# A change to a kernel

A Trainium2 kernel in raw Bass. Each change is traced through the code before it is run; then its result is given, and at the end why.

## The inputs

From the reference program:

~~~python
D_MODEL = 1024
BATCH = 1
SEQ = 512
DEPTH = 2
N_MIXERS = 2
N_POOL_GROUPS = 4
POOL_GROUP = D_MODEL // N_POOL_GROUPS
POOL_WINDOWS = (2, 4, 8, 16)
N_HEADS = 16
QK_NOPE = 64
QK_ROPE = 32
V_HEAD = 64
Q_LORA = D_MODEL // 4
KV_LORA = D_MODEL // 8
ROPE_THETA = 10000.0
D_FF = 11 * D_MODEL // 4
Q_BLOCK = 128
EPS = 1e-6
N_MOD = 9
N_POOL_LAYERS = (DEPTH + 1) // 2
N_MLA_LAYERS = DEPTH // 2
ATTN_SCALE = (QK_NOPE + QK_ROPE) ** -0.5
HEAD_DIM = 64
SB_HEADS = 8
SB_WIDTH = SB_HEADS * HEAD_DIM
NSA_HEADS = 8
NSA_KV_HEADS = 2
NSA_GROUP = NSA_HEADS // NSA_KV_HEADS
NSA_WIDTH = NSA_HEADS * HEAD_DIM
NSA_KV_WIDTH = NSA_KV_HEADS * HEAD_DIM
NSA_BRANCHES = 3
CMP_LEN = 32
CMP_STRIDE = 16
CMP_HIDDEN = 256
SEL_BLOCK = 64
SEL_TOP_N = 8
WINDOW = 512
NORM_EPS = 1e-6
FORCED_BONUS = 1e4
NEG_INF = -1e30
N_IN = 4 * SB_WIDTH + NSA_WIDTH + 6 * NSA_KV_WIDTH + NSA_BRANCHES * NSA_HEADS + NSA_WIDTH + 2 * D_MODEL
_drawn_inputs = setup_inputs
def setup_inputs(seed=0):
    out = dict(first_inputs(seed))
    for name, value in second_inputs(seed + 1).items():
        if name != "x":
            out[name + "_2"] = value
    return out
def setup_inputs(seed=0):
    import zlib
    import numpy as np
    out = dict(_drawn_inputs(seed))
    spreads = {}
    factors = {'pool_b': 3.956,
     'mla_q_norm': 6.183,
     'norm_g_2': 8.0,
     'q_norm_g_2': 8.0,
     'k_norm_g_2': 8.0,
     'cmp_pe_2': 8.0,
     'cmp_b1_2': 8.0}
    for name, (base, spread) in spreads.items():
        noise = np.random.default_rng([zlib.crc32(name.encode()), seed]).standard_normal(out[name].shape)
        drawn = base * np.exp(spread * noise) if base else spread * noise
        out[name] = __import__('jax').numpy.asarray(drawn.astype(out[name].dtype))
    for name, factor in factors.items():
        out[name] = (out[name] * factor).astype(out[name].dtype)
    return out
~~~

## The kernel

This version passes the check below. Parts that the changes do not touch are left out, as marked.

~~~python
from contextlib import ExitStack
import numpy as np
import concourse.bass as bass
from concourse import mybir
ALU = mybir.AluOpType
ACT = mybir.ActivationFunctionType
AXX = mybir.AxisListType.X
F32 = mybir.dt.float32
F32R = mybir.dt.float32r
I32 = mybir.dt.int32
P = 128
D = 1024
S = 512
# ... lines 14 to 30 left out
        self.sem, self.values, self.planned, self.given = sem, {}, 0, 0
# ... lines 32 to 39 left out
    def at(self, label):
        return self.values[label]
    def give(self, instruction, label):
        self.given += 1
        assert self.values[label] == self.given, (label, self.values[label], self.given)
        instruction.then_inc(self.sem, 1)
# ... lines 46 to 50 left out
        self.tile, self.sem, self.count, self.free = tile, sem, 0, None
# ... lines 52 to 54 left out
class Chain:
    def __init__(self, engine, sem):
        self.engine, self.sem, self.n = engine, sem, 0
    def link(self, instruction):
        instruction.then_inc(self.sem, 1)
        self.n += 1
    def sync(self):
        self.engine.wait_ge(self.sem, self.n)
# ... lines 63 to 67 left out
        self.at, self.n = {}, 0
    def add(self, name, n):
        self.at[name] = self.n
# ... lines 71 to 81 left out
def kernel_program(nc, stream, ada, xT, params, consts, constsr, pool_band, mla_rope, rope_cst,
                   pos, w2, held, out, NU):
    col = param_columns()
    with ExitStack() as ctx:
        top = [(nc.sbuf_base + 63) // 64 * 64]
        def at(name, shape, dt=F32):
            size = 4 * int(np.prod(shape[1:]))
            made = nc.alloc_sbuf_tensor_at(name, shape, dt, offset=top[0])
            top[0] += (size + 31) // 32 * 32
            return made
        x_base = top[0]
        X = at("X", [P, NC, S])
        keys_hi = nc.alloc_sbuf_tensor_at("keys_hi", [P, 2, 2, S], F32R, offset=x_base)
        keys_lo = nc.alloc_sbuf_tensor_at("keys_lo", [P, 2, 2, S], F32R, offset=x_base + 16 * S)
# ... lines 96 to 106 left out
        tb = at("tb", [P, 2, S])
# ... lines 108 to 178 left out
        psum = ctx.enter_context(nc.psum_tensor("psum", [P, 8, S], F32))
# ... lines 180 to 205 left out
        spread = Signal(sem("spread"))
# ... lines 207 to 209 left out
        scaled = Signal(sem("scaled"))
        part_hi = Signal(sem("part_hi"))
        h_ready = Signal(sem("h_ready"))
# ... lines 213 to 372 left out
        def low_gpsimd(pool, u):
            pool.wait_ge(hi_ready, u + 1)
            pool.tensor_tensor(w_lo[:, u % RING], source[u][0], w_hi[:, u % RING].bitcast(F32),
                               ALU.subtract).then_inc(lo_ready, 1)
# ... lines 377 to 385 left out
        def three_passes(pe, dst, weights, moving, first=True, last=True, skip=False):
            n, total = 0, 3 * len(weights)
            for wi, mi in ((0, 0), (1, 0), (0, 1)):
                for w, m in zip(weights, moving):
                    mm = pe.matmul(dst, w[wi], m[mi], start=(first and n == 0),
                                   stop=(last and n == total - 1), skip_group_check=skip)
                    n += 1
            return mm
# ... lines 394 to 401 left out
        def dense_first(pe, L, u, g, units, lag=4):
            for k in range(NC + lag):
                if k < NC:
                    pe.wait_ge(h_ready.sem, h_ready.at((L, k)))
# ... lines 406 to 446 left out
        def full_act(act, L, sources):
            for c, (src, wait) in enumerate(sources):
# ... lines 449 to 466 left out
        def pre_act(act, L, shift=None, between=None):
            for c in range(NC):
                act.wait_ge(scaled.sem, scaled.at((L, c)))
# ... lines 470 to 479 left out
        def scale_dve(dve, L, c, columns):
            if c >= 2:
                dve.wait_ge(h_ready.sem, h_ready.at((L, c - 2)))
# ... lines 483 to 500 left out
        def pre_dve(dve, L, columns, shift=None):
# ... lines 502 to 507 left out
        def post_chunk_act(act, L, n, g, y, scale=1.0 / 32, bias=0.0):
# ... lines 509 to 680 left out
        def ada_rows(dve, j, acc, ks):
            for k in ks:
# ... lines 683 to 685 left out
                src = ada_raw[:, k % 2]
# ... lines 687 to 1091 left out
        def pool_pe(pe, L):
            u, g = own[L, "u"], own[L, "g"]
            for group in range(4):
# ... lines 1095 to 1097 left out
                pe.wait_ge(h_ready.sem, h_ready.at((L, 2 * group + 1)))
# ... lines 1099 to 1110 left out
            pe.wait_ge(h_ready.sem, h_ready.at((L, "band")))
            for c in range(NC):
# ... lines 1113 to 1117 left out
                for t in range(4):
# ... lines 1119 to 1121 left out
                    for z in (z_hi, z_lo):
                        mm = pe.matmul(bank(g + c)[:, q0:q1], z[:, t, feat],
                                       band_hi[:, kind, c // 2, b0:b0 + q1 - q0],
                                       start=(t == 0 and z is z_hi), stop=(t == 3 and z is z_lo),
                                       skip_group_check=True)
# ... lines 1127 to 1133 left out
        def pool_act(act, L, before):
# ... lines 1135 to 1147 left out
            act.wait_ge(scaled.sem, scaled.at((L, "columns")))
# ... lines 1149 to 1180 left out
        def softmax_pe(pe, L, A, extra):
            last = 4 * A["tasks"]
# ... lines 1183 to 1218 left out
        def values_pe(pe, L, A, t, passes):
            g, first, final, dst = A["group"](t)
# ... lines 1221 to 1234 left out
        def softmax_act(act, L, A, extra):
            last = 4 * A["tasks"]
            def hi(k):
                t, i = divmod(k, 4)
                act.wait_ge(turned.sem, turned.at((L, k)))
# ... lines 1240 to 1247 left out
            for k in range(last):
# ... lines 1249 to 1251 left out
                if k >= 2:
                    act.wait_ge(turned.sem, turned.at((L, k - 2)))
# ... lines 1254 to 1262 left out
        def softmax_dve(dve, order, L, A, extra):
            last = 4 * A["tasks"]
# ... lines 1265 to 1306 left out
        turned = Signal(sem("turned"))
# ... lines 1308 to 1451 left out
        ROPE_ROWS = {0: (64, 64), 1: (32, 32), 2: (96, 64), 3: (0, 32)}
        def mla_extra(L):
# ... lines 1454 to 1473 left out
            def high(act, kind, p):
# ... lines 1475 to 1477 left out
                if kind == "q":
                    for t in (2 * p, 2 * p + 1):
                        src, to = ROPE_ROWS[t % 4]
                        for a, b in ((qt_hi, qr_hi), (qt_lo, qr_lo)):
                            act.dma_start(a[to:to + 32, t % 4].bitcast(F32), b[src:src + 32, t // 4].bitcast(F32)).then_inc(rope_moved[p % 2], 16)
# ... lines 1483 to 1540 left out
        def mla_pe(pe, L):
# ... lines 1542 to 1554 left out
            pe.wait_ge(h_ready.sem, h_ready.at((L, "cq", 1)))
# ... lines 1556 to 1562 left out
            for r in range(4):
                pe.wait_ge(evac.sem, evac.at(("g", g + r)))
                if r:
                    pe.wait_ge(scaled.sem, scaled.at((L, "rot", r - 2 if r >= 2 else "k")))
# ... lines 1567 to 1570 left out
            pe.wait_ge(h_ready.sem, h_ready.at((L, "rot", 3)))
# ... lines 1572 to 1583 left out
        def split_value_act(act, label, src, hi, factor=1.0):
            act.wait_ge(scaled.sem, scaled.at(label))
            part_hi.give(act.activation(hi, src, ACT.Copy, scale=factor), label)
        def split_value_dve(dve, label, src, hi, lo):
            dve.wait_ge(part_hi.sem, part_hi.at(label))
            h_ready.give(dve.tensor_tensor(lo, src, hi.bitcast(F32), ALU.subtract), label)
        def mla_act(act, order, L):
            u, g = own[L, "u"], own[L, "g"]
            def zeros(c):
                tile = (qt_hi, qt_lo, kt_hi, kt_lo)[c // 2]
                rows, first = ((slice(96, 128), 0), (slice(0, 32), 1))[c % 2]
                act.activation(tile[rows, first:4:2], ones[rows, 0:1].unsqueeze(2).broadcast_to((32, 2, S)), ACT.Copy, scale=0.0)
            pre_act(act, L, 12, between=zeros)
            for tile in (vt_hi, vt_lo):
                op = act.activation(tile[:, :, :, 1, :].rearrange("p a b n -> p (a b) n"),
                                    ones[:, 0:1].unsqueeze(2).broadcast_to((P, 8, 64)), ACT.Copy, scale=0.0)
# ... lines 1600 to 1610 left out
            for c in range(2):
                split_value_act(act, (L, "cq", c), ta[:, c], cq_hi[:, c])
            split_value_act(act, (L, "kv"), tb[:, 0], kv_hi[:])
            act.wait_ge(scaled.sem, scaled.at((L, "rot", "k")))
            for rows, first in ((slice(64, 96), 0), (slice(32, 64), 1)):
                op = act.activation(kt_hi[rows, first:4:2], tb[rows, 1:2].broadcast_to((32, 2, S)), ACT.Copy)
# ... lines 1617 to 1620 left out
            for r in range(4):
                split_value_act(act, (L, "rot", r), tb[:, r % 2], qr_hi[:, r])
# ... lines 1623 to 1633 left out
        def rotate_dve(dve, order, label, src, cos, sin, swapped, dst):
            order.step(dve.tensor_tensor(dst, src, cos, ALU.mult))
            dve.wait_ge(sums.sem, sums.at(label))
            order.step(dve.tensor_tensor(std[:, :dst.shape[1]], swapped, sin, ALU.mult))
            scaled.give(dve.tensor_tensor(dst, dst, std[:, :dst.shape[1]], ALU.add), label)
        def mla_dve(dve, order, L):
# ... lines 1640 to 1650 left out
            for c in range(2):
                scaled.give(dve.scalar_tensor_tensor(out=ta[:, c], in0=lat[:, c], scalar=par[:, qn + c:qn + c + 1],
                                                     in1=psum[:, 6], op0=ALU.mult, op1=ALU.mult), (L, "cq", c))
            dve.wait_ge(spread.sem, spread.at((L, "nkv")))
            scaled.give(dve.scalar_tensor_tensor(out=tb[:, 0], in0=lat[:, 2], scalar=par[:, kn:kn + 1],
                                                 in1=psum[:, 5], op0=ALU.mult, op1=ALU.mult), (L, "kv"))
            for c in range(2):
                split_value_dve(dve, (L, "cq", c), ta[:, c], cq_hi[:, c], cq_lo[:, c])
            split_value_dve(dve, (L, "kv"), tb[:, 0], kv_hi[:], kv_lo[:])
            dve.wait_ge(stage_loaded, own[L, "loaded"])
            rotate_dve(dve, order, (L, "rot", "k"), lat[:, 3], mrope[:, 0], mrope[:, 1], psum[:, 4], tb[:, 1])
            dve.wait_ge(part_hi.sem, part_hi.at((L, "rot", "k")))
            for rows, first in ((slice(64, 96), 0), (slice(32, 64), 1)):
                op = dve.tensor_tensor(kt_lo[rows, first:4:2], tb[rows, 1:2].broadcast_to((32, 2, S)),
                                       kt_hi[rows, first:4:2].bitcast(F32), ALU.subtract)
            h_ready.give(op, (L, "rot", "k"))
# ... lines 1667 to 1670 left out
            def by_cosine(r):
                dve.wait_ge(evac.sem, evac.at(("g", g + r)))
                dve.wait_ge(h_ready.sem, h_ready.at((L, "rot", r - 2 if r >= 2 else "k")))
                order.link(dve.tensor_tensor(tb[:, r % 2], rotary(r), mrope[:, 0], ALU.mult))
            def by_sine(r):
                dve.wait_ge(sums.sem, sums.at((L, "rot", r)))
                order.step(dve.tensor_tensor((std, rstd)[r % 2][:], psum[:, ROTARY_BANKS[r % 2]], mrope[:, 1],
                                             ALU.mult))
                scaled.give(dve.tensor_tensor(tb[:, r % 2], tb[:, r % 2], (std, rstd)[r % 2][:], ALU.add),
                            (L, "rot", r))
            for first in (0, 2):
# ... lines 1682 to 1685 left out
                for r in (first, first + 1):
                    split_value_dve(dve, (L, "rot", r), tb[:, r % 2], qr_hi[:, r], qr_lo[:, r])
# ... lines 1688 to 1732 left out
        nq_hi = at("nq_hi", [P, 4, S], F32R)
        q_lo_base = top[0]
        nq_lo = at("nq_lo", [P, 4, S], F32R)
        after_q = top[0]
        rotated_k = at("rotated_k", [P, 2, S])
        kc_hi = at("kc_hi", [P, 2, 32], F32R)
        kc_lo = at("kc_lo", [P, 2, 32], F32R)
# ... lines 1740 to 1753 left out
        vc_hi = at("vc_hi", [P, 3, 64], F32R)
        vc_lo = at("vc_lo", [P, 3, 64], F32R)
        rc = at("rc", [P, 6])
        halves = at("halves", [P, 24])
        pn_base = top[0]
        pn = at("pn", [P, 2, S])
        pt_base = top[0]
# ... lines 1761 to 1766 stand in the diff
        inv_hi = shared("inv_hi", std_base, [P, S], F32R)
        inv_lo = shared("inv_lo", rstd_base, [P, S], F32R)
        pick = shared("pick", zb_base + 4 * S, [P, 12 * 64], F32R)
        nf = at("nf", [P, 6, S])
        zk = at("zk", [P, 2, 2, S // 2])
        top[0] = pt_base
        pt1 = [[at("pt1_hi", [P, 13, P], F32R), at("pt1_lo", [P, 13, P], F32R)]]
# ... lines 1774 to 1824 left out
        def plan_hybrid(l):
# ... lines 1826 to 1858 left out
            for h in range(8):
                if h % 2 == 0:
                    prod.plan(("sb", L, h))
                else:
# ... lines 1863 to 1866 left out
                    h_ready.plan((L, "ya", h // 2))
# ... lines 1868 to 1917 left out
            scaled.plan((L, "vc"), (L, "angle", 0), (L, "angle", 1), (L, "f", 0), (L, "f", 1))
            part_hi.plan((L, "pick"), (L, "f", 0), (L, "f", 1), (L, "inv"))
            h_ready.plan((L, "f", 0), (L, "f", 1), (L, "inv"))
            for n in range(2):
                scaled.plan((L, "rot", n))
            scaled.plan((L, "gates"))
            for n in range(2, ITEMS):
                scaled.plan((L, "rot", n))
            scaled.plan((L, "xn", 6), (L, "rot", 6))
            for n in range(7):
                part_hi.plan((L, "rot", n))
                h_ready.plan((L, "rot", n))
# ... lines 1930 to 1932 left out
            def plan_values(t):
                if t % 6 == 5:
# ... lines 1935 to 1938 left out
                    h_ready.plan((L, "yb", t // 6))
# ... lines 1940 to 1971 left out
        def natural_pe(pe, u, g, per_unit, width, units_of, between=None):
            for m in range(units_of):
# ... lines 1974 to 1978 left out
                for t in range(4):
# ... lines 1980 to 1982 left out
                    mm = three_passes(
# ... lines 1984 to 1986 left out
                        first=(m == 0), last=(m == units_of - 1))
# ... lines 1988 to 1990 left out
        def sb_blocks(L, m):
            h, e = divmod(m, 2)
            if e == 0:
                return [(3, slice(3 * P, S), 4 + h % 2, 0), (2, slice(2 * P, S), 4 + h % 2, P)]
            g = own[L, "sbg", 0] + h // 2 + (2 if h % 2 else 0)
            return [(1, slice(P, S), 6 + h % 2, 0), (0, slice(0, S), g % 4, 0)]
        def sb_spans(L, m):
            blocks_of = sb_blocks(L, m)
            if m % 2 == 0:
                return [(psum[:, blocks_of[0][2], 0:3 * P], slice(0, 3 * P))]
            return [(psum[:, b, 0:S - j * P], slice(SB_AT[j], SB_AT[j] + S - j * P)) for j, _, b, _ in blocks_of]
        def sb_all(m):
            return slice(0, 3 * P) if m % 2 == 0 else slice(3 * P, SB_ALL)
        def sb_keys(pair):
            if pair < 2:
                return ka[:, pair, 0], ka[:, pair, 1]
            return keys_hi[:, :, pair % 2], keys_lo[:, :, pair % 2]
        def sb_pe(pe, L):
            def z(m):
# ... lines 2010 to 2017 left out
                for j, q, b, at_ in sb_blocks(L, m):
                    keys = slice(j * P, (j + 1) * P)
                    three_passes(pe, psum[:, b, at_:at_ + S - j * P],
                                 [(k_hi[:, h % 2, keys], k_lo[:, h % 2, keys])],
                                 [(ya_hi[:, h // 2, q], ya_lo[:, h // 2, q])],
                                 first=(at_ == 0), last=False, skip=True)
                    mm = pe.matmul(psum[:, b, at_:at_ + P], crr[:, R_IDENT], crr[:, R_STRICT_T], start=False,
                                   stop=True, skip_group_check=True)
                zs.give(mm, (L, m))
            def accumulate(m):
                pe.wait_ge(softplus.sem, softplus.at((L, m)))
                for j, q, b, at_ in sb_blocks(L, m):
                    for jj in range(j, 4):
                        dst = psum[:, b, at_ + (jj - j) * P:at_ + S - j * P]
                        for part in (sp_hi, sp_lo):
                            mm = pe.matmul(dst, crr[:, R_NEGTRI if jj == j else R_NEGONES],
                                           part[:, m // 2 % 2, SB_AT[jj]:SB_AT[jj] + S - jj * P],
                                           start=False, stop=True, skip_group_check=True)
                exponent.give(mm, (L, m))
            def values(h):
# ... lines 2038 to 2042 left out
                for wi, mi in ((0, 0), (1, 0), (0, 1)):
                    for j in range(4):
                        v = (va_hi, va_lo)[wi][:, j, h // 2, h % 2:h % 2 + 2, :].rearrange("p a n -> p (a n)")
                        span = slice(SB_AT[j], SB_AT[j] + S - j * P)
                        mm = pe.matmul(bank(g)[:, j * P:S], v, weights_low(h, span) if mi else wt_hi[h % 2][:, span],
                                       start=(n == 0 and h % 2 == 0), stop=(n == 11 and h % 2 == 1),
                                       skip_group_check=True)
# ... lines 2050 to 2059 left out
        def sb_act(act, order, L):
            def exps(m):
                if m < 16:
# ... lines 2063 to 2065 left out
                    for src, to in sb_spans(L, m):
                        order.link(act.activation(sb_t[:, to], src, ACT.Abs))
                    order.sync()
                    order.link(act.activation(sb_t[:, sb_all(m)], sb_t[:, sb_all(m)], ACT.Exp, scale=-1.0))
# ... lines 2070 to 2073 left out
            def weigh(m):
# ... lines 2075 to 2078 left out
                for n, (src, to) in enumerate(spans):
                    op = act.activation(sb_w[:, to], src, ACT.Exp)
                    if n + 1 < len(spans):
                        order.link(op)
# ... lines 2083 to 2097 left out
        def sb_out_act(act, L, p):
            act.wait_ge(evac.sem, evac.at(("g", own[L, "sbg", p])))
            part_hi.give(act.activation(ya_hi[:, p], rstd[:], ACT.Copy), (L, "ya", p))
        def sb_dve(dve, order, L):
            def softpluses(m):
# ... lines 2103 to 2105 left out
                for src, to in sb_spans(L, m):
                    order.link(dve.scalar_tensor_tensor(out=sb_t[:, to], in0=src, scalar=0.0,
# ... lines 2108 to 2111 left out
                softplus.give(dve.tensor_tensor(lo, t, hi.bitcast(F32), ALU.subtract), (L, m))
            def split_weights(m):
# ... lines 2114 to 2119 left out
                if m % 4 == 3:
                    spans = [slice(spans[0].start, WT_LAST), slice(WT_LAST, SB_ALL)]
                for n, span in enumerate(spans):
                    op = dve.tensor_tensor(weights_low(h, span), sb_w[:, span], wt_hi[h % 2][:, span].bitcast(F32),
                                           ALU.subtract)
                    if n + 1 < len(spans):
                        order.link(op)
                weights_lo.give(op, (L, m))
            def out(p, phase):
                g = own[L, "sbg", p]
                if phase == 0:
                    dve.wait_ge(prod.sem, prod.at(("g", g)))
                    if p:
                        dve.wait_ge(h_ready.sem, h_ready.at((L, "ya", p - 1)))
                    dve.wait_ge(value.sem, value.at((L, "za", p)))
                    evac.give(dve.tensor_tensor(rstd[:], bank(g), za[:, p], ALU.mult), ("g", g))
                else:
                    dve.wait_ge(part_hi.sem, part_hi.at((L, "ya", p)))
                    h_ready.give(dve.tensor_tensor(ya_lo[:, p], rstd[:], ya_hi[:, p].bitcast(F32),
                                                   ALU.subtract), (L, "ya", p))
# ... lines 2140 to 2150 left out
        def nsa_attention(l):
            L = ("hy", l)
            def parts(t):
                return t // 6, t % 6 // 3, t % 3
            def run(pe, t, i, dst):
                c, side, b = parts(t)
                if t == 2 and i == 0:
                    pe.wait_ge(h_ready.sem, h_ready.at((L, "rot", 6)))
                    pe.wait_ge(evac.sem, evac.at(("g", own[L, "gb"] + G_W[1])))
                q = slice(i * P, (i + 1) * P)
# ... lines 2161 to 2168 stand in the diff
                return pe.matmul(dst, crr[:, R_IDENT], crr[:, R_NEG31, 32 * i:32 * i + 32],
                                 start=False, stop=True, skip_group_check=True)
            def values(t, j):
                c, side, b = parts(t)
                pick = ((lambda v: v[:, j, b, side:side + 2, :]) if b < 2 else
                        (lambda v: v[:, side:side + 2, :]))
                pair = (nv_hi, nv_lo) if b < 2 else (vc_hi, vc_lo)
# ... lines 2176 to 2183 left out
            return {
# ... lines 2185 to 2187 left out
                "moving": lambda m, t, rows, j: pt1[t % 2][m][0:rows, 4 * j:3 * j + 4, :]
# ... lines 2189 to 2203 left out
        def merge_pe(pe, L, k):
            for x in range(MERGE_STEP * k, MERGE_STEP * (k + 1)):
# ... lines 2206 to 2213 left out
                moving = ((ya_hi, ya_lo) if kind == "a" else (h_hi, h_lo))[mi][:, c]
                mm = pe.matmul(merge_bank(f), weight, moving, start=(n == 0), stop=(n == 3 * per - 1),
                               skip_group_check=True)
# ... lines 2217 to 2220 left out
        def merge_act(act, L, k):
            for f in merge_ends(k - 1):
                kind, i, unit = MERGE[f]
                if kind == "a":
                    continue
                act.wait_ge(prod.sem, prod.at(("f", L, f)))
                if kind == "ga":
                    if i >= 2:
                        act.wait_ge(filled.sem, filled.at((L, MERGE.index(("a", i - 2, unit - i % 2 - 1)))))
                    dst = sq[:, i % 2]
                else:
                    dst = gate_b[:, i]
                gated.give(act.activation(dst, merge_bank(f), ACT.Tanh, scale=0.5), (L, f))
# ... lines 2234 to 2244 left out
        def nsa_extra(L):
            def run(eng, who, k, phase=0):
# ... lines 2247 to 2269 left out
                if who == "act":
                    eng.wait_ge(evac.sem, evac.at(("g", g)))
                    part_hi.give(eng.activation(nq_hi[:, c], rstd[:], ACT.Copy), (L, "yb", c))
                    return
                for s in steps:
                    if s == 0:
                        eng.wait_ge(prod.sem, prod.at(("g", g)))
                        if c:
                            eng.wait_ge(h_ready.sem, h_ready.at((L, "yb", c - 1)))
                        eng.wait_ge(value.sem, value.at((L, "zb", c)))
                        evac.give(eng.tensor_tensor(rstd[:], sparse_out(c), zb[:, c], ALU.mult), ("g", g))
                    else:
                        eng.wait_ge(part_hi.sem, part_hi.at((L, "yb", c)))
                        h_ready.give(eng.tensor_tensor(nq_lo[:, c], rstd[:], nq_hi[:, c].bitcast(F32),
# ... lines 2284 to 2292 stand in the diff
            c = col.at["k_norm_2"] + 3 * l + (1, 2, 0)[n - 4]
            return par[:, c:c + 1]
        def item_act(act, l, n):
            L, g = ("hy", l), own[("hy", l), "gb"] + B_Q + n
            act.wait_ge(prod.sem, prod.at(("g", g)))
            if n >= 2:
                act.wait_ge(sums.sem, sums.at((L, "rot", n - 2)))
            act.activation(sq[:, n % 2], bank(g), ACT.Square)
            sq_ready.give(act.activation(item(n)[0], bank(g), ACT.Copy, scale=item_gain(l, n)), (L, "n", n))
        def item_pe(pe, L, n):
            pe.wait_ge(sq_ready.sem, sq_ready.at((L, "n", n)))
            pe.matmul(psum[0:2 * ITEMS, 7], halves[:, 10 - 2 * n:22 - 2 * n], sq[:, n % 2], start=(n == 0),
                      stop=(n == ITEMS - 1), skip_group_check=True)
            if n >= 2:
                pe.wait_ge(turned_in.sem, turned_in.at((L, n - 2)))
            sums.give(pe.matmul(psum[:, 4 + n % 2], crf[:, 1], item(n)[0], start=True, stop=True), (L, "rot", n))
        def item_cosine_dve(dve, l, n):
            L, g = ("hy", l), own[("hy", l), "gb"] + B_Q + n
            dve.wait_ge(sq_ready.sem, sq_ready.at((L, "n", n)))
            evac.give(dve.scalar_tensor_tensor(out=item(n)[1], in0=bank(g), scalar=item_gain(l, n), in1=rcos[:, 0:S],
                                               op0=ALU.mult, op1=ALU.mult), ("g", g))
        def item_sine_dve(dve, order, L, n):
            dve.wait_ge(sums.sem, sums.at((L, "rot", n)))
            turned_in.give(dve.tensor_tensor(tb[:, n % 2], psum[:, 4 + n % 2], rsin[:, 0:S], ALU.mult), (L, n))
            dve.wait_ge(turned_in.sem, turned_in.at((L, n)))
            order.link(dve.tensor_tensor(item(n)[1], item(n)[1], tb[:, n % 2], ALU.add))
        def roots_act(act, L):
            act.wait_ge(sums.sem, sums.at((L, "rot", ITEMS - 1)))
            std_ready.give(act.activation(std[0:2 * ITEMS], psum[0:2 * ITEMS, 7], ACT.Sqrt, scale=1.0 / 64,
                                          bias=eps[0:2 * ITEMS, 0:1]), (L, "n"))
        def inverses_act(act, L):
            act.wait_ge(rstd_ready.sem, rstd_ready.at((L, "n")))
            part_hi.give(act.activation(inv_hi[0:2 * ITEMS], rstd[0:2 * ITEMS], ACT.Copy), (L, "inv"))
        def inverses_dve(dve, L):
            dve.wait_ge(std_ready.sem, std_ready.at((L, "n")))
            rstd_ready.give(dve.reciprocal(rstd[0:2 * ITEMS], std[0:2 * ITEMS]), (L, "n"))
            dve.wait_ge(part_hi.sem, part_hi.at((L, "inv")))
            h_ready.give(dve.tensor_tensor(inv_lo[0:2 * ITEMS], rstd[0:2 * ITEMS],
                                           inv_hi[0:2 * ITEMS].bitcast(F32), ALU.subtract), (L, "inv"))
        def item_spread_pe(pe, L, n):
            if n >= 2:
                pe.wait_ge(scaled.sem, scaled.at((L, "rot", n - 2)))
            rows = pick[0:2 * ITEMS, P * n:P * n + P]
            pe.matmul(psum[:, 6 + n % 2], rows, inv_hi[0:2 * ITEMS], start=True, stop=False)
            spread.give(pe.matmul(psum[:, 6 + n % 2], rows, inv_lo[0:2 * ITEMS], start=False, stop=True),
# ... lines 2338 to 2361 stand in the diff
            for rows, side in SIDES:
                for tile in (keys_hi, keys_lo):
                    order.link(dve.memset(tile[rows, 1 - side].bitcast(F32), 0.0))
        KEY = {"x": slice(0, 32), "turned": slice(32, 64), "scratch": slice(64, 96)}
        def key_square_act(act, l):
            L = ("hy", l)
            act.wait_ge(evac.sem, evac.at(("g", own[L, "gb"] + G_W[0])))
            sq_ready.give(act.activation(sq[:, 0, 0:32], kcf[:], ACT.Square), (L, "n", 6))
# ... lines 2370 to 2376 left out
        def key_rotate_pe(pe, L):
            pe.wait_ge(scaled.sem, scaled.at((L, "xn", 6)))
            sums.give(pe.matmul(psum[:, 6, 0:32], crf[:, 1], tb[:, 1, KEY["x"]], start=True, stop=True), (L, "rot", 6))
        def key_norm_dve(dve, l):
# ... lines 2381 to 2384 left out
            scaled.give(dve.scalar_tensor_tensor(out=tb[:, 1, KEY["x"]], in0=kcf[:], scalar=item_gain(l, 6),
                                                 in1=rstd[:, 0:32], op0=ALU.mult, op1=ALU.mult), (L, "xn", 6))
        def key_rotate_dve(dve, order, L):
            dst, scratch = tb[:, 1, KEY["turned"]], tb[:, 1, KEY["scratch"]]
            dve.wait_ge(scaled.sem, scaled.at((L, "xn", 6)))
            order.step(dve.tensor_tensor(dst, tb[:, 1, KEY["x"]], rcos[:, S:S + 32], ALU.mult))
            dve.wait_ge(sums.sem, sums.at((L, "rot", 6)))
            order.step(dve.tensor_tensor(scratch, psum[:, 6, 0:32], rsin[:, S:S + 32], ALU.mult))
            scaled.give(dve.tensor_tensor(dst, dst, scratch, ALU.add), (L, "rot", 6))
        def key_hi_act(act, L):
            act.wait_ge(scaled.sem, scaled.at((L, "rot", 6)))
# ... lines 2396 to 2406 stand in the diff
            attention = nsa_attention(l)
            u, g = own[L, "ua"], own[L, "ga"]
            if l == 1:
                full_pe(pe, L)
                spread_pe(pe, (L, "pre"), 5, 5)
            dense_first(pe, L, u, g, 4)
            for c in range(4, 8):
                dense(pe, u + c, g + c)
# ... lines 2415 to 2429 left out
            def hidden(kv, m):
                to = g + G_H[kv]
                if m == 0:
                    pe.wait_ge(h_ready.sem, h_ready.at((L, "f", kv)))
# ... lines 2434 to 2439 left out
                mm = three_passes(pe, bank(to)[0:62, 0:256], fs, ws, first=(m == 0), last=(m == 3), skip=True)
                prod.give(mm, ("u", v))
            def transposed(kv):
# ... lines 2443 to 2445 left out
                for half in range(2):
                    mm = pe.transpose(bank(to)[:, 62 * half:62 * half + 62],
                                      tb[0:62, 0, P * half:P * half + P], ident[0:62, 0:62])
# ... lines 2449 to 2465 left out
            pe.wait_ge(h_ready.sem, h_ready.at((L, "inv")))
# ... lines 2467 to 2490 left out
            pe.wait_ge(h_ready.sem, h_ready.at((L, "rot", ITEMS - 1)))
            softmax_pe(pe, L, attention, nsa_extra(L))
            u, g = own[L, "uc"], own[L, "gc"]
            pe.wait_ge(h_ready.sem, h_ready.at((L, "yb", 3)))
            pe.wait_ge(gated.sem, gated.at((L, len(MERGE) - 1)))
            for n in range(NC):
                pe.wait_ge(lo_ready, u + n // 2 + 1)
                free_bank(pe, g + n)
                mm = three_passes(pe, bank(g + n), unit_blocks(u + n // 2, range(4 * (n % 2), 4 * (n % 2) + 4)),
                                  chunks_of(nq_hi, nq_lo, range(4)))
# ... lines 2501 to 2504 left out
            for k in range(NC):
                pe.wait_ge(h_ready.sem, h_ready.at((L, "mg", k)))
                mm = three_passes(pe, bank(g), unit_blocks(u, [k]), [(mg_hi[:, k], mg_lo(k))],
                                  first=(k == 0), last=(k == NC - 1))
            prod.give(mm, ("u", u))
            free_bank(pe, g + 1)
            for n in range(1, NC):
                pe.wait_ge(lo_ready, u + n + 1)
                mm = three_passes(pe, bank(g + n), unit_blocks(u + n, range(NC)),
# ... lines 2514 to 2517 left out
        def hybrid_act(act, order, l, before):
# ... lines 2519 to 2532 left out
            if l == 0:
                act.wait_ge(stage_loaded, own[L, "loaded0"])
                part_hi.give(act.activation(crr[:], cload[:], ACT.Copy), "crr")
            for c in range(8):
                split_hi(act, u + c + RING)
                if c < 4:
                    evac_split_act(act, g + c, ya_hi[:, c], 0.125)
                    continue
# ... lines 2541 to 2543 left out
                for rows, side in SIDES:
                    op = act.activation(sb_keys(c - 4)[0][rows, side], bank(g + c)[rows], ACT.Copy)
# ... lines 2546 to 2548 left out
            for t in range(4):
                act.wait_ge(prod.sem, prod.at(("g", g + 8 + t)))
                evac_hi.give(act.activation(
                    va_hi[:, t, :, 0:3:2, :], bank(g + 8 + t).rearrange("p (a b n) -> p a b n", a=4, b=2),
                    ACT.Copy), g + 8 + t)
# ... lines 2554 to 2564 left out
            def trig(k):
                act.wait_ge(scaled.sem, scaled.at((L, "angle", k)))
                value.give(act.activation((rsin, rcos)[k][:], flat((tb, sq)[k], TAB), ACT.Sin), (L, "trig", k))
# ... lines 2568 to 2576 left out
            def high(p):
# ... lines 2578 to 2624 left out
            high(19)
            high(20)
            hidden_silu(0)
            high(21)
            high(22)
            gate_hidden(2)
            high(23)
            key_square_act(act, l)
            high(24)
# ... lines 2634 to 2638 left out
            act.wait_ge(scaled.sem, scaled.at((L, "vc")))
            evac_hi.give(act.activation(vc_hi[0:NCMP, 0:3:2, :],
                                        bank(g + G_W[1])[0:NCMP, 0:P].rearrange("p (a n) -> p a n", a=2),
                                        ACT.Copy), g + G_W[1])
# ... lines 2643 to 2645 left out
            for n in range(NC):
                if n % 2 == 0:
                    split_hi(act, u + n // 2 + LEAD)
                split_value_act(act, (L, "mg", n), sq[:, n % 2], mg_hi[:, n], 0.5)
# ... lines 2650 to 2653 left out
        def tables_dve(dve, order, L):
# ... lines 2655 to 2658 left out
            order.link(dve.tensor_scalar(a[:, S + 31:S + 32], t[:, 31:32], 1.0 / 32, None, ALU.mult))
# ... lines 2660 to 2667 left out
            for k in range(2):
                r = flat((tb, sq)[k], TAB)
                order.step(dve.tensor_scalar(t, a, 1 / two_pi, 0.25 * k, ALU.mult, ALU.add))
                order.step(dve.tensor_scalar(t, t, magic, None, ALU.add))
                order.step(dve.tensor_scalar(t, t, magic, None, ALU.subtract))
# ... lines 2673 to 2677 left out
                scaled.give(dve.tensor_scalar(r, r, 3.1415925, -3.1415925, ALU.min, ALU.max), (L, "angle", k))
            dve.wait_ge(value.sem, value.at((L, "trig", 1)))
            order.step(dve.tensor_scalar(rsin[:], rsin[:], rc[:, 1:2], None, ALU.mult))
        def hybrid_dve(dve, order, l):
# ... lines 2682 to 2688 left out
            order.link(dve.memset(va_hi[:, :, :, 1, :].bitcast(F32), 0.0))
            order.step(dve.memset(va_lo[:, :, :, 1, :].bitcast(F32), 0.0))
            for c in range(8):
                split_lo(dve, u + c + LEAD)
                if c < 4:
# ... lines 2694 to 2696 left out
                    order.link(dve.memset(ka[rows, :, 1 - c // 2, 1 - side].bitcast(F32), 0.0))
                    evac_split_dve(dve, g + c, ya_hi[:, c], ya_lo[:, c], 0.125)
                    continue
# ... lines 2700 to 2703 left out
                for rows, side in SIDES:
                    op = dve.tensor_tensor(lo[rows, side], bank(g + c)[rows], hi[rows, side].bitcast(F32), ALU.subtract)
# ... lines 2706 to 2709 left out
            for t in range(4):
                dve.wait_ge(evac_hi.sem, evac_hi.at(g + 8 + t))
                evac.give(dve.tensor_tensor(
                    va_lo[:, t, :, 0:3:2, :], bank(g + 8 + t).rearrange("p (a b n) -> p a b n", a=4, b=2),
                    va_hi[:, t, :, 0:3:2, :].bitcast(F32), ALU.subtract), ("g", g + 8 + t))
# ... lines 2715 to 2720 left out
            order.link(dve.memset(nv_hi[:, :, :, 1, :].bitcast(F32), 0.0))
            order.link(dve.memset(nv_lo[:, :, :, 1, :].bitcast(F32), 0.0))
            order.link(dve.memset(kcf[:], 0.0))
            order.link(dve.memset(vc_lo[:].bitcast(F32), 0.0))
            order.link(dve.memset(kc_hi[:].bitcast(F32), 0.0))
            order.link(dve.memset(kc_lo[:].bitcast(F32), 0.0))
            scaled.give(dve.memset(vc_hi[:].bitcast(F32), 0.0), (L, "vc"))
            order.step(dve.memset(halves[:], 0.0))
            order.link(dve.memset(halves[0:64, 10:11], 1.0))
            order.link(dve.memset(halves[64:128, 11:12], 1.0))
            c = col.at["q_norm_2"] + l
            order.link(dve.tensor_scalar(qgain[:], par[:, c:c + 1], 0.125, None, ALU.mult))
            order.sync()
            tables_dve(dve, order, L)
            for kv in range(2):
                dve.wait_ge(prod.sem, prod.at(("g", g + kv)))
                for side in range(2):
                    for odd in range(2):
                        op = dve.tensor_copy(zk[64 * odd:64 * odd + 64, kv, side],
                                             bank(g + kv)[64 * side:64 * side + 64, odd:S:2])
                        if side + odd < 2:
                            order.link(op)
                evac.give(op, ("g", g + kv))
            for kv in range(2):
                pe_col = col.at["cmp_pe"] + 32 * l + 16 * kv
                dve.wait_ge(evac.sem, evac.at(("g", g + kv)))
                for side in range(2):
                    for a in range(2):
                        blocks_of = zk[:, kv, side].rearrange("p (j b) -> p b j", b=8)[:, :, a:a + 31]
                        dst = f_sum[kv][:].rearrange("p (q s j) -> p q s j", q=16, s=2)[:, 8 * a:8 * a + 8, side]
                        op = dve.tensor_tensor(dst, blocks_of,
                                               par[:, pe_col + 8 * a:pe_col + 8 * a + 8].unsqueeze(2).broadcast_to((P, 8, 31)),
                                               ALU.add)
                        if side == 1 and a == 1:
                            scaled.give(op, (L, "f", kv))
                        else:
                            order.link(op)
            for kv in range(2):
                split_value_dve(dve, (L, "f", kv), f_sum[kv][:], (f_hi, f1_hi)[kv][:], (f_lo, f1_lo)[kv][:])
# ... lines 2760 to 2766 left out
            for t in range(4):
                dve.wait_ge(evac_hi.sem, evac_hi.at(g + G_N + t))
                order.link(dve.tensor_tensor(
                    nv_lo[:, t, :, 0:3:2, :],
                    bank(g + G_N + t)[:, 0:256].rearrange("p (a b n) -> p a b n", a=2, b=2),
                    nv_hi[:, t, :, 0:3:2, :].bitcast(F32), ALU.subtract))
# ... lines 2773 to 2781 left out
            def hidden_out(kv):
                dve.wait_ge(prod.sem, prod.at(("g", g + G_H[kv])))
                evac.give(dve.tensor_copy(tb[0:62, 0, 0:256], bank(g + G_H[kv])[0:62, 0:256]), ("g", g + G_H[kv]))
# ... lines 2785 to 2789 left out
            for t in range(4):
                op = dve.tensor_scalar(gt[:, t, 0:8], gt[:, t, 0:8], rc[:, 2 + t:3 + t], None, ALU.mult)
                if t < 3:
                    order.link(op)
                else:
                    scaled.give(op, (L, "gates"))
            gate_hidden(0)
            scale_pair(2)
            scale_pair(4)
            gate_hidden(1)
            hidden_out(0)
            hidden_turned(0)
            gate_hidden(2)
            dve.wait_ge(prod.sem, prod.at(("g", g + G_W[0])))
            evac.give(dve.tensor_copy(kcf[:, 0:NCMP], bank(g + G_W[0])[:, 0:NCMP]), ("g", g + G_W[0]))
            hidden_out(1)
            hidden_turned(1)
# ... lines 2807 to 2813 stand in the diff
                vc_hi[0:NCMP, 0:3:2, :].bitcast(F32), ALU.subtract), ("g", g + G_W[1]))
            dve.wait_ge(scaled.sem, scaled.at((L, "gates")))
            softmax_dve(dve, order, L, attention, nsa_extra(L))
            g = own[L, "gc"]
            def merge_lo(n):
                dve.wait_ge(part_hi.sem, part_hi.at((L, "mg", n)))
                h_ready.give(dve.scalar_tensor_tensor(out=mg_lo(n), in0=sq[:, n % 2], scalar=0.5,
                                                      in1=mg_hi[:, n].bitcast(F32), op0=ALU.mult,
                                                      op1=ALU.subtract), (L, "mg", n))
            for n in range(NC):
                dve.wait_ge(prod.sem, prod.at(("g", g + n)))
                if n >= 2:
                    dve.wait_ge(h_ready.sem, h_ready.at((L, "mg", n - 2)))
# ... lines 2827 to 2832 left out
                scaled.give(dve.tensor_tensor(m, m, merged_a(n), ALU.add), (L, "mg", n))
# ... lines 2834 to 2849 left out
        last = ("hy", 1)
# ... lines 2851 to 2856 left out
        def _(sp):
# ... lines 2858 to 2873 left out
            for c in range(NC):
                sp.wait_ge(*stream_ready(last, c))
# ... lines 2876 to 2956 left out
def hybrid_units(units, blocks, w_in, cmp_w1, w_up_a, w_up_b, w_out):
# ... lines 2958 to 2969 left out
    def by_rows(m, per):
# ... lines 2971 to 2973 left out
        for k in range(0, NC, per):
            part = b[k:k + per].transpose(1, 0, 2).reshape(P, -1)
            made.append(np.concatenate([part, np.zeros((P, UNIT - part.shape[1]), f)], 1))
# ... lines 2977 to 3091 left out
~~~

## The check

Each version is built for the chip and then run in the instruction-level simulator with its race detector on. The run must end, and the outputs must be finite and agree with the reference within bounds. A version can fail by a data race, a semaphore race, a deadlock, NaN or inf, wrong values, a read of memory that it has not written, or a refusal by the build. The simulator fills memory that was never written with NaN and refuses most reads of bytes that still belong to an earlier tile.

## Change 1, to the kernel above

~~~diff
--- before.py
+++ after.py
@@ -1761,6 +1761,7 @@
         def shared(name, tile, shape, dt=F32):
             return nc.alloc_sbuf_tensor_at(name, shape, dt, offset=tile)
         rotated_q = shared("rotated_q", q_lo_base, [P, 4, S])
+        nq_first, nq_second = nq_hi, nq_lo
         f_sum = [shared("f_sum0", f_lo_base, [P, 992]), shared("f_sum1", pn_base, [P, 992])]
         f1_hi = shared("f1_hi", ta_base, [P, 992], F32R)
         f1_lo = shared("f1_lo", pn_base, [P, 992], F32R)
@@ -2161,8 +2162,9 @@
                 w = (i + 1) * P if b < 2 else 32
                 moving = ((keys_hi[:, side, b, 0:w], keys_lo[:, side, b, 0:w]) if b < 2 else
                           (kc_hi[:, side], kc_lo[:, side]))
-                three_passes(pe, dst, [(nq_hi[:, c, q], nq_lo[:, c, q])], [moving], last=False,
-                             skip=True)
+                both_halves = (nq_first, nq_second)[side][:, c, q]
+                for part in range(2):
+                    pe.matmul(dst, both_halves, moving[part], start=(part == 0), stop=False, skip_group_check=True)
                 if b < 2:
                     return pe.matmul(dst[:, i * P:(i + 1) * P], crr[:, R_IDENT], crr[:, R_CAUSAL],
                                      start=False, stop=True, skip_group_check=True)
@@ -2284,9 +2286,9 @@
                                                        ALU.subtract), (L, "yb", c))
             return run
         def item(n):
-            if n < 4:
-                return nf[:, n], rotated_q[:, n], nq_hi[:, n], nq_lo[:, n]
-            return nf[:, n], rotated_k[:, n - 4], None, None
+            return nf[:, n], rotated_q[:, n] if n < 4 else rotated_k[:, n - 4]
+        def item_scaled(n):
+            return tb[:, n % 2] if n < 4 else rotated_k[:, n - 4]
         def item_gain(l, n):
             if n < 4:
                 return qgain[:]
@@ -2338,24 +2340,27 @@
                         (L, "n", n))
         def item_scale_dve(dve, order, L, n):
             dve.wait_ge(spread.sem, spread.at((L, "n", n)))
-            scaled.give(dve.tensor_tensor(item(n)[1], item(n)[1], psum[:, 6 + n % 2], ALU.mult), (L, "rot", n))
+            scaled.give(dve.tensor_tensor(item_scaled(n), item(n)[1], psum[:, 6 + n % 2], ALU.mult), (L, "rot", n))
         SIDES = ((slice(0, 64), 0), (slice(64, 128), 1))
+        OTHER = (slice(64, 128), slice(0, 64))
         def item_hi_act(act, L, n):
-            if n < 4:
-                split_value_act(act, (L, "rot", n), item(n)[1], item(n)[2])
-                return
             act.wait_ge(scaled.sem, scaled.at((L, "rot", n)))
             for rows, side in SIDES:
-                op = act.activation(keys_hi[rows, side, n - 4], rotated_k[rows, n - 4], ACT.Copy)
+                dst = (nq_first, nq_second)[side][rows, n] if n < 4 else keys_hi[rows, side, n - 4]
+                op = act.activation(dst, item_scaled(n)[rows], ACT.Copy)
             part_hi.give(op, (L, "rot", n))
         def item_lo_dve(dve, order, L, n):
-            if n < 4:
-                split_value_dve(dve, (L, "rot", n), item(n)[1], item(n)[2], item(n)[3])
-                return
             dve.wait_ge(part_hi.sem, part_hi.at((L, "rot", n)))
             for rows, side in SIDES:
-                op = dve.tensor_tensor(keys_lo[rows, side, n - 4], rotated_k[rows, n - 4],
-                                       keys_hi[rows, side, n - 4].bitcast(F32), ALU.subtract)
+                src = item_scaled(n)[rows]
+                if n < 4:
+                    tile = (nq_first, nq_second)[side]
+                    op = dve.tensor_tensor(tile[OTHER[side], n], src, tile[rows, n].bitcast(F32), ALU.subtract)
+                    continue
+                high = keys_hi[rows, side, n - 4].bitcast(F32)
+                order.link(dve.tensor_copy(keys_hi[OTHER[side], side, n - 4], high))
+                order.link(dve.tensor_tensor(keys_lo[rows, side, n - 4], src, high, ALU.subtract))
+                op = dve.tensor_tensor(keys_lo[OTHER[side], side, n - 4], src, high, ALU.subtract)
             h_ready.give(op, (L, "rot", n))
         def key_zeros_dve(dve, order, l):
             dve.wait_ge(x_held, 16 * (l + 1))
@@ -2396,11 +2401,13 @@
             for rows, side in SIDES:
                 op = act.activation(kc_hi[rows, side], tb[rows, 1, KEY["turned"]], ACT.Copy)
             part_hi.give(op, (L, "rot", 6))
-        def key_lo_dve(dve, L):
+        def key_lo_dve(dve, order, L):
             dve.wait_ge(part_hi.sem, part_hi.at((L, "rot", 6)))
             for rows, side in SIDES:
-                op = dve.tensor_tensor(kc_lo[rows, side], tb[rows, 1, KEY["turned"]], kc_hi[rows, side].bitcast(F32),
-                                       ALU.subtract)
+                src, high = tb[rows, 1, KEY["turned"]], kc_hi[rows, side].bitcast(F32)
+                order.link(dve.tensor_copy(kc_hi[OTHER[side], side], high))
+                order.link(dve.tensor_tensor(kc_lo[rows, side], src, high, ALU.subtract))
+                op = dve.tensor_tensor(kc_lo[OTHER[side], side], src, high, ALU.subtract)
             h_ready.give(op, (L, "rot", 6))
         def hybrid_pe(pe, l):
             L = ("hy", l)
@@ -2807,7 +2814,7 @@
             key_norm_dve(dve, l)
             gate_hidden(3)
             key_rotate_dve(dve, order, L)
-            key_lo_dve(dve, L)
+            key_lo_dve(dve, order, L)
             dve.wait_ge(evac_hi.sem, evac_hi.at(g + G_W[1]))
             evac.give(dve.tensor_tensor(
                 vc_lo[0:NCMP, 0:3:2, :], bank(g + G_W[1])[0:NCMP, 0:P].rearrange("p (a n) -> p a n", a=2),
~~~

### Trace

1. Hunks in the diff's order.
 - Names: `nq_first, nq_second = nq_hi, nq_lo`. No allocation. `rotated_q` already lies at `q_lo_base`, on `nq_lo`.
 - `run`: `three_passes` (3 matmuls) becomes 2 matmuls, with stationary `both_halves` [128,128] and moving `keys_*`/`kc_*`, into the same PSUM `dst`.
 - `item` loses two fields. `item_scaled(n)` gives `tb[:, n % 2]` for n<4 and `rotated_k[:, n - 4]` otherwise.
 - `item_scale_dve`, `item_hi_act`, `item_lo_dve`: outputs go to `tb`, to halves of `nq_first`/`nq_second`, and to the other half of `keys_hi`/`keys_lo`. Signals scaled, part_hi and h_ready under ("rot", n) stay.
 - `key_lo_dve`: takes `order` and fills the other half of `kc_hi`/`kc_lo`. Its printed call passes `order`.

2. Is the sum the same? Before, `keys_hi[:, side, b]` held the key in the side's 64 rows and zeros in the rest, and three passes gave qhi·khi + qlo·khi + qhi·klo. Now, for side 0, `nq_first[0:64, n]` is hi and `nq_first[64:128, n]` is `src - hi`, since `OTHER[0]` is `slice(64, 128)`. For side 1, `nq_second[64:128, n]` is hi and `nq_second[0:64, n]` is lo. With khi in all 128 rows, part 0 gives qhi·khi + qlo·khi. With klo in all rows, part 1 gives qhi·klo + qlo·klo. The only extra is qlo·klo, a tiny and correct term. The values match for b = 0, 1 from `keys_*` and for b = 2 from `kc_*`.

3. Do the accumulation flags hold? Part 0 has start=True and part 1 start=False. The mask matmul then has start=False, stop=True, as printed. The first matmul covers the whole `dst`, w = 128 at i=0, 384 at i=2 and 512 at i=3. The mask lands inside those columns, or on 32 columns for b=2. One start per call of `run` remains, as three_passes with `n == 0` issued.

4. Does the alias of `rotated_q` and `nq_lo` lose data? For n=0, `item_scale_dve` reads `rotated_q[:, 0]` and writes `tb[:, 0]`, giving scaled ("rot",0) on that very instruction. ACT waits `scaled.at((L, "rot", n))` before writing `nq_second[64:128, 0]`, which overlays `rotated_q[64:128, 0]`. That read is over. DVE then waits part_hi and writes `nq_second[0:64, 0]`, overlaying bytes that its own scale has already read. Index n touches only slice n, so `rotated_q[:, 1..3]` survives until its own scale. The old in-place trick needed lo written over its source; the copy through `tb` removes that need.

5. Is `tb[:, n % 2]` free when the scale writes it? Earlier users are the tables, where ACT reads `flat((tb, sq)[k], TAB)` and DVE waits for `value.at((L, "trig", 1))`, and the sine scratch, which DVE writes and reads itself. Scale n waits for spread, which needs `inv_hi` and `inv_lo`, which come from roots over all ITEMS sums. Could a sine still write `tb` after the first scale? DVE's `inverses_dve` waits std_ready, which follows sums of item ITEMS-1. That alone does not place the sine of the last item, because `item_spread_pe` does not wait on turned_in. But `item_scale_dve(5)` consumes the finished `rotated_k`. The exact placement of the last sines against the first scale is in left-out lines.

6. Scale 2 reuses `tb[:, 0]` after item 0. Who orders ACT's read of item 0 before it? `item_lo_dve(0)` waits `part_hi.at((L, "rot", 0))`, which ACT gives on its second op; ScalarE is strict FIFO in the Trainium skill's PSUM page. If lo 0 and lo 1 run on DVE before scale 2, the reuse is ordered. `scaled.plan` lists rot 0, rot 1, gates, then rot 2 on, and the code calls `scale_pair(2)` and `scale_pair(4)` as units. A pair that scales two and then splits two satisfies this. The body of `scale_pair` is left out, so a lagged split cannot be excluded. Two slots match a pair exactly.

7. Later users of `tb`: `hidden_out(0)` writes `tb[0:62, 0, 0:256]` after `scale_pair(2)` and `scale_pair(4)` on the same engine, and key_norm writes `tb[:, 1, KEY["x"]]` later still. If the split of item 2 and item 3 is inside its pair, ACT's reads are already behind the part_hi wait. Pair 4 does not use `tb`, because n=4, 5 select `rotated_k`.

8. Are the new DVE instructions legal? `tensor_tensor(tile[OTHER[side], n], src, tile[rows, n]...)` has both inputs on the same `rows`, so they start in one quadrant, which the Trainium skill's VectorE page asks for. Only the output starts 64 partitions away. The unchanged zk copy likewise reads rows `64 * side` and writes rows `64 * odd`, so shifted outputs are in use. Shapes are [64, 512] for items and [64, 32] for `kc`. Outputs are F32R and inputs are bitcast to F32, so the matmul operands are written under F32R.

9. Neighbours on DVE for n=4: copy `keys_hi[64:128,0,0]` from `keys_hi[0:64,0,0]`, then lo into rows 0:64, then lo into rows 64:128. Side 1 follows on `keys_*[...,1,...]`. No op reads what an earlier one of the group wrote; all read `high` and `src`, made by ACT and by the earlier scale, behind the part_hi wait. h_ready rides the last op. Could the earlier linked ops be unfinished then? The VectorE queue is strict FIFO and, by the Trainium skill's VectorE page, the next op waits for the pipe to empty, so the last completion covers them. For n<4 the two ops write different tiles and are independent. The links only raise the private `order` count, which `sync` reads from `n`.

10. `keys_hi` also serves the stick-breaking branch for pairs 2 and 3 through `sb_keys`, which needs zeros in the other halves. Do the copies spoil those? The old ACT writes already replaced `keys_hi[rows, side, n - 4]` whole, at an earlier moment than these copies, so any SB matmul reading that slice must already be behind them. In the next layer `key_zeros_dve(l)` waits `x_held, 16 * (l + 1)` and clears both other halves of both tiles again, so layer 1 does not inherit filled halves.

11. `kc_hi` and `kc_lo` are zeroed each layer, ACT fills `kc_hi[rows, side]`, and DVE copies after `part_hi.at((L, "rot", 6))`. Columns of `kcf` beyond NCMP are memset to 0, so the source is written. PE waits h_ready ("rot", 6) at t=2, i=0.

12. Reuse of `nq_hi`/`nq_lo` for yb: slice c is written after `prod.at(("g", g))` of group c. Since t//6 = c, task 6c+5 is the last score reading slice c and precedes its values on PE. MATMULs complete in program order, so both tiles are free. PE enters the scores after `h_ready.at((L, "rot", ITEMS - 1))`, which by count covers rot 0 to 5.

13. Weighing: algebra, alias, flags and lanes all close. The riskiest new access is the reuse of `tb[:, n % 2]` by scale n+2, closed by `dve.wait_ge(part_hi.sem, part_hi.at((L, "rot", n)))` in the split, given pairwise order; a lagged split would make it a data race. No printed line shows a fault, so a pass is forecast.

Verdict before the run: it passes the check (chance of passing: 85 in 100).

### Result

The version failed with a data race.

~~~text
RaceCondition: Single-core race (core 0)
WRITE(tb_59) without proper synchronization with prior op READ(tb_59) which is DVE instruction #1998, but this WRITE is only synchronized with DVE instructions through #1997.
Prior Instruction I-30492 : DVE TensorTensor wait:S[part_hi]>=76 out=[dt.float32r@nq_hi_140_set+131072:[[2048, 64], [1, 512]]] in=[dt.float32@tb_59_set:[[1024, 64], [1, 512]], dt.float32@nq_hi_140_set:[[2048, 64], [1, 512]]] op=AluOpType.subtract 
Current Instruction I-30505 : DVE TensorTensor wait:S[spread]>=18 out=[dt.float32@tb_59_set:[[1024, 128], [1, 512]]] in=[dt.float32@rotated_q_159_set+1024:[[2048, 128], [1, 512]], dt.float32@psum_set+3072:[[4096, 128], [1, 512]]] op=AluOpType.mult  update:S[scaled]++1
~~~

## Trying a fix

The prior read has row step 1024 and offset 0 in `tb`, and writes `nq_hi` at 64 * 2048 = 131072: `item_lo_dve(0)`, side 0. The current write reads `rotated_q` + 1024 = 2 * 512: `item_scale_dve(2)`, sent to `tb[:, 0]` by the new `item_scaled`. It follows in the DVE queue, but waits only for spread, whose PE chain waits for scaled 0, not for the split. The `part_hi` wait covers ACT's read; DVE's own read #1998 stays uncovered. A repair must wait for the completion of split n - 2, which `h_ready` signals. The same slip is at the later `tb` writes in `hidden_out` and key_norm. The new copies into `keys_hi[OTHER[side], ...]` also follow linked memsets, whose place in the DVE queue is in left-out lines.

~~~diff
--- before.py
+++ after.py
@@ -2340,4 +2340,6 @@
                         (L, "n", n))
         def item_scale_dve(dve, order, L, n):
+            if 2 <= n < 4:
+                dve.wait_ge(h_ready.sem, h_ready.at((L, "rot", n - 2)))
             dve.wait_ge(spread.sem, spread.at((L, "n", n)))
             scaled.give(dve.tensor_tensor(item_scaled(n), item(n)[1], psum[:, 6 + n % 2], ALU.mult), (L, "rot", n))
@@ -2351,4 +2353,6 @@
             part_hi.give(op, (L, "rot", n))
         def item_lo_dve(dve, order, L, n):
+            if n >= 4:
+                order.sync()
             dve.wait_ge(part_hi.sem, part_hi.at((L, "rot", n)))
             for rows, side in SIDES:
@@ -2788,4 +2792,5 @@
                     item_lo_dve(dve, order, L, n)
             def hidden_out(kv):
+                dve.wait_ge(h_ready.sem, h_ready.at((L, "rot", 3)))
                 dve.wait_ge(prod.sem, prod.at(("g", g + G_H[kv])))
                 evac.give(dve.tensor_copy(tb[0:62, 0, 0:256], bank(g + G_H[kv])[0:62, 0:256]), ("g", g + G_H[kv]))
~~~

`h_ready` rides the last subtraction of split n - 2, so its wait covers both reads before scale 2 or 3 overwrites the slot. The wait for rot 3 covers `hidden_out` and the later key_norm, and `order.sync()` covers the memsets under the copies. No signal count changes. A split placed after its waiter in left-out lines would deadlock, but the pairwise calls make that unlikely. A further overlap hidden by the first race is the larger risk. Chance of passing: 84 in 100.

The patched version passed the check.

The run confirms that the patched version passes in the simulator; it was not run on a chip. The wait in `item_scale_dve` cures the reported race. It lets scale n start only after split n - 2, and the two slots stay. The wait in `hidden_out` and `order.sync()` in `item_lo_dve` were not run alone. The sentence "The same slip is at the later `tb` writes" goes too far. `scale_pair(4)` stands before `hidden_out(0)`, and `item_lo_dve` for item 4 waits for a `part_hi` that ACT gives only after `scaled` of item 4. If each pair splits its own items, that `scaled` comes from a DVE instruction behind the splits of items 2 and 3, so their reads of `tb` are already covered and the wait in `hidden_out` is spare. The body of `scale_pair` and the call of `key_zeros_dve` are left out, so the need for either extra wait is not shown.

## Why change 1 failed

The race detector's message gives the deciding rule: on VectorE, a write after a read needs a wait or an explicit drain that covers the read, and program order does not count. Before the change each item was scaled in place in its own `rotated_q[:, n]` or `rotated_k[:, n - 4]`, so no scale reused another's slot. Harm on a chip is unclear: the Trainium skill states that the VectorE queue is strict FIFO, but its measured stale cases are reads after writes.

The trace in hindsight. Step 6 went wrong. It asked only about ACT's read of item 0 and closed on `part_hi.at((L, "rot", 0))`; DVE's own reads of `tb` in the subtracts come after that wait and were never tested against scale 2. Step 13 repeated that closure. 

Step 9 leaned on the pipe emptying between ops, although the Trainium skill's VectorE page says this is not a data-visibility fence and that an unheld op starts earlier. Its conclusion, that the last completion covers the earlier reads, is one that the patch also relies on, and the check accepted it.

The printed code showed the missing idiom: `by_cosine` waits `h_ready` of `r - 2` before rewriting `tb[:, r % 2]`, and the merge loop waits `(L, "mg", n - 2)` before its step. In the failing version `item_scale_dve` waits only on `spread`.

To carry over. When a change moves a per-item result into a rotating two-slot buffer, list every reader of a slot, including the rewriting engine's own, and find the semaphore path, direct or through another engine, that covers each before the slot is rewritten. An increment by a later compute instruction of the reading engine serves as well.
